# A change to a kernel

A Trainium2 kernel in Tile. Each change is traced through the code before it is run; then its result is given, and at the end why.

## The inputs

From the reference program:

~~~python
D_MODEL = 1024
BATCH = 1
SEQ = 256
DEPTH = 1
SSM_EXPAND = 2
D_INNER = SSM_EXPAND * D_MODEL
SSM_HEAD_DIM = 64
SSM_HEADS = D_INNER // SSM_HEAD_DIM
SSM_GROUPS = 4
D_STATE = 128
CONV_WIDTH = 4
SSD_CHUNK = 128
CONV_DIM = D_INNER + 2 * SSM_GROUPS * D_STATE
ATTN_HEADS = 16
KV_HEADS = 4
HEAD_DIM = 64
WINDOW = 128
N_EXPERTS = 32
TOP_K = 4
D_FF = D_MODEL
SWIGLU_LIMIT = 7.0
SWIGLU_ALPHA = 1.702
MOE_BLOCK = 256
N_BRANCHES = 2
LN_EPS = 1e-5
RMS_EPS = 1e-5
DEEPNORM_ALPHA = (2 * DEPTH) ** 0.25
DEEPNORM_BETA = (8 * DEPTH) ** -0.25
IN_SPLITS = (D_INNER, CONV_DIM, SSM_HEADS, ATTN_HEADS * HEAD_DIM, KV_HEADS * HEAD_DIM, KV_HEADS * HEAD_DIM, N_BRANCHES * D_MODEL)
IN_DIM = sum(IN_SPLITS)
V_SPLIT_INDEX = 5
kernel_name = 'hybrid_ssd_swa_moe_deepnorm'
~~~

The reference program's inputs, by name, type and shape:

~~~text
x: float32 [1, 256, 1024]
w_in: float32 [1, 1024, 8736]
conv_w: float32 [1, 4, 3072]
conv_b: float32 [1, 3072]
dt_bias: float32 [1, 32]
a_log: float32 [1, 32]
d_skip: float32 [1, 32]
ssm_norm_w: float32 [1, 2048]
w_ssm_out: float32 [1, 2048, 1024]
attn_sinks: float32 [1, 16]
w_attn_out: float32 [1, 1024, 1024]
b_gates: float32 [1, 2048]
w_mix_out: float32 [1, 1024, 1024]
ln1_g: float32 [1, 1024]
ln1_b: float32 [1, 1024]
w_router: float32 [1, 1024, 32]
b_router: float32 [1, 32]
w_gate_up: float32 [1, 32, 1024, 2048]
b_gate_up: float32 [1, 32, 2048]
w_down: float32 [1, 32, 1024, 1024]
b_down: float32 [1, 32, 1024]
ln2_g: float32 [1, 1024]
ln2_b: float32 [1, 1024]
~~~

## The kernel

This version passes the check below.

~~~python
import math
from contextlib import ExitStack
import concourse.bass as bass
import concourse.tile as tile
from concourse import mybir
from concourse._compat import with_exitstack
F = mybir.dt.float32
R = mybir.dt.float32r
I32 = mybir.dt.int32
AF = mybir.ActivationFunctionType
OP = mybir.AluOpType
AX = mybir.AxisListType
P = 128
D = 1024
NT = 256
KD = D // P
DI = 2048
NH = 32
NG = 4
NE = 32
CAP = 64
ALPHA = 2.0 ** 0.25
OFF_Z, OFF_XBC, OFF_DT, OFF_Q, OFF_K, OFF_V, OFF_G = 0, 2048, 5120, 5152, 6176, 6432, 6688
NEG = -1.0e30
NGRAN = 21
AH, LA = 8, 3
NATIVE = set()
TB = {"w1": 4, "w2": 5, "w4": 3}
@with_exitstack
def hybrid_layer(ctx, tc, x, w_in, conv_w, conv_b, dt_bias, a_log, d_skip, norm_w, w_ssm_out,
                 sinks, w_attn_out, b_gates, w_mix, ln1_g, ln1_b, w_router, b_router,
                 w_gate_up, b_gate_up, w_down, b_down, ln2_g, ln2_b, out, dbg=None, cap=CAP):
    nc = tc.nc
    dbg = dbg or {}
    ctx.enter_context(tc.manual_schedule())
    const = ctx.enter_context(tc.tile_pool(name="const", bufs=1))
    gran = ctx.enter_context(tc.tile_pool(name="gran", bufs=NGRAN))
    psum = ctx.enter_context(tc.tile_pool(name="psum", bufs=8, space=bass.MemoryType.PSUM))
    def gtile(name, dt=F):
        return gran.tile([P, 2048], dt, name=name, tag="g")
    def bank(name):
        return psum.tile([P, 512], F, name=name, tag="bank")
    def act(o, i, func=AF.Copy, **kw):
        return nc.scalar.activation(o, i, func, **kw)
    def tt(o, a, b, op):
        return nc.vector.tensor_tensor(o, a, b, op=op)
    def ts(o, a, s1, s2, op0, op1=None):
        if op1 is None:
            return nc.vector.tensor_scalar(o, a, s1, None, op0=op0)
        return nc.vector.tensor_scalar(o, a, s1, s2, op0=op0, op1=op1)
    def stt(o, a, s, b, op0, op1, **kw):
        return nc.vector.scalar_tensor_tensor(o, a, s, b, op0=op0, op1=op1, **kw)
    def mm(o, l, r, start, stop):
        return nc.tensor.matmul(o, l, r, start=start, stop=stop)
    def rows(ap, n, off=0):
        return bass.AP(tensor=ap.tensor, offset=ap.offset + off, ap=[[0, P], [1, n]])
    def sub_lo(lo, src, hi):
        tt(lo, src, hi.bitcast(F), OP.subtract)
    stream = []
    def add(ap, b):
        stream.append((ap, b))
    def w_cols(w, k0, nk, c0, nb):
        return w[0, k0 * P:(k0 + nk) * P, c0:c0 + nb].rearrange("(k p) n -> p k n", p=P)
    st = {"dma": 0, "split": 0, "ahead": 3, "la": 1}
    raws, splits = {}, {}
    def prefetch(upto):
        while st["dma"] < min(upto, len(stream)):
            i = st["dma"]
            ap, nb = stream[i]
            t = gtile(f"raw{i}")
            nc.sync.dma_start(t.rearrange("p (k n) -> p k n", n=nb), ap)
            raws[i] = t
            st["dma"] += 1
    native = set()
    def do_split(i):
        raw = raws.pop(i)
        if i in native:
            splits[i] = (raw,)
            return
        hi = gtile(f"whi{i}", R)
        lo = gtile(f"wlo{i}", R)
        act(hi, raw)
        sub_lo(lo, raw, hi)
        splits[i] = (hi, lo)
    def weights(i):
        prefetch(i + 1 + st["ahead"])
        while st["split"] <= min(i + st["la"], len(stream) - 1):
            do_split(st["split"])
            st["split"] += 1
        nb = stream[i][1]
        return tuple(t.rearrange("p (k n) -> p k n", n=nb) for t in splits.pop(i))
    S_V = len(stream)
    add(w_cols(w_in, 0, 8, OFF_V, 256), 256)
    S_XBC = len(stream)
    XBC_ORDER = [8, 9, 10, 11, 0, 1, 2, 3, 4, 5, 6, 7]
    for j in XBC_ORDER:
        add(w_cols(w_in, 0, 8, OFF_XBC + 256 * j, 256), 256)
    S_Q = len(stream)
    for j in range(4):
        add(w_cols(w_in, 0, 8, OFF_Q + 256 * j, 256), 256)
    S_K = len(stream)
    add(w_cols(w_in, 0, 8, OFF_K, 256), 256)
    S_G = len(stream)
    for j in range(8):
        add(w_cols(w_in, 0, 8, OFF_G + 256 * j, 256), 256)
    S_Z = len(stream)
    for g in range(4):
        for kh in range(2):
            add(w_cols(w_in, 4 * kh, 4, OFF_Z + 512 * g, 512), 512)
    S_AO = len(stream)
    for j in range(4):
        add(w_cols(w_attn_out, 0, 8, 256 * j, 256), 256)
    S_SO = len(stream)
    for j in range(4):
        for kh in range(2):
            add(w_cols(w_ssm_out, 8 * kh, 8, 256 * j, 256), 256)
    S_MIX = len(stream)
    for hf in range(2):
        for kh in range(2):
            add(w_cols(w_mix, 4 * kh, 4, 512 * hf, 512), 512)
    S_E = len(stream)
    slots = []
    for e in range(NE + 1):
        for kind, x_, w, c0 in (("g", e, w_gate_up, 0), ("d", e - 1, w_down, 0), ("l", e, w_gate_up, 1024)):
            if 0 <= x_ < NE:
                for kp in range(4):
                    if (kind, kp) in NATIVE:
                        native.add(len(stream))
                    slots.append((kind, x_, kp))
                    add(w[0, x_, 256 * kp:256 * (kp + 1), c0:c0 + 1024].rearrange("(k p) n -> p k n", p=P), 1024)
    front = ExitStack()
    work = front.enter_context(tc.tile_pool(name="work", bufs=2))
    xn = gtile("xn")
    xn3 = xn.rearrange("p (c d) -> p c d", d=D)
    nc.sync.dma_start(xn3, x[0].rearrange("(c p) d -> p c d", p=P))
    wdt = work.tile([P, KD, 32], F, name="wdt", tag="w1", bufs=TB["w1"])
    nc.sync.dma_start(wdt, w_in[0, :, OFF_DT:OFF_DT + 32].rearrange("(k p) n -> p k n", p=P))
    prefetch(3)
    cnat = work.tile([P, P], F, name="cnat", tag="w1", bufs=TB["w1"])
    nc.scalar.dma_start(cnat[0:96], conv_w[0].rearrange("t (b p) -> (t b) p", p=P))
    nc.scalar.dma_start(cnat[96:120], conv_b[0].rearrange("(b p) -> b p", p=P))
    dtb = work.tile([32, 1], F, name="dtb", bufs=1)
    nc.scalar.dma_start(dtb, dt_bias[0].rearrange("(p o) -> p o", o=1))
    alog = work.tile([P, 32], F, name="alog", bufs=1)
    nc.scalar.dma_start(alog, rows(a_log, 32))
    dsk = work.tile([P, 32], F, name="dsk", bufs=1)
    nc.scalar.dma_start(dsk, rows(d_skip, 32))
    snk = work.tile([P, 16], F, name="snk", bufs=1)
    nc.scalar.dma_start(snk, rows(sinks, 16))
    gnat = work.tile([16, P], F, name="gnat", tag="w1", bufs=TB["w1"])
    nc.scalar.dma_start(gnat, b_gates[0].rearrange("(b p) -> b p", p=P))
    bgn = gran.tile([32, 2048], F, name="bgn", tag="g")
    nc.scalar.dma_start(bgn, b_gate_up[0])
    jp = work.tile([P, P], F, name="jp", tag="w1", bufs=TB["w1"])
    nc.gpsimd.iota(jp, pattern=[[1, P]], base=0, channel_multiplier=-1,
                   allow_small_or_imprecise_dtypes=True)
    ident = const.tile([P, P], F, name="ident")
    ts(ident, jp, 0.0, None, OP.is_equal)
    tle = work.tile([P, P], F, name="tle", bufs=1)
    ts(tle, jp, 0.0, None, OP.is_ge)
    tgt = work.tile([P, P], F, name="tgt", bufs=1)
    ts(tgt, jp, 0.0, None, OP.is_lt)
    tgtr = work.tile([P, P], R, name="tgtr", bufs=1)
    ts(tgtr, jp, 0.0, None, OP.is_lt)
    slt = const.tile([P, P], F, name="slt")
    ts(slt, jp, 0.0, None, OP.is_gt)
    msk = work.tile([P, 2 * P], F, name="msk", bufs=1)
    ts(msk[:, 0:P], slt, NEG, None, OP.mult)
    ts(msk[:, P:2 * P], slt, 1.0, -NEG, OP.subtract, OP.mult)
    xh = gtile("xh", R).rearrange("p (k t) -> p k t", t=NT)
    xl = gtile("xl", R).rearrange("p (k t) -> p k t", t=NT)
    for kk in range(4):
        pb = bank(f"xt{kk}").rearrange("p (k c t) -> p k c t", k=2, c=2)
        for k2 in range(2):
            for c in range(2):
                nc.tensor.transpose(pb[:, k2, c], xn3[:, c, (2 * kk + k2) * P:(2 * kk + k2 + 1) * P], ident)
        v = pb.rearrange("p k c t -> p k (c t)")
        act(xh[:, 2 * kk:2 * kk + 2], v)
        sub_lo(xl[:, 2 * kk:2 * kk + 2], v, xh[:, 2 * kk:2 * kk + 2])
    pc = bank("pc")
    nc.tensor.transpose(pc[:, 0:120], cnat[0:120], ident[0:120, 0:120])
    nc.tensor.transpose(pc[:, 128:144], gnat, ident[0:16, 0:16])
    ccol = work.tile([P, 120], F, name="ccol", bufs=1)
    act(ccol, pc[:, 0:120])
    gcol = work.tile([P, 16], F, name="gcol", bufs=1)
    act(gcol, pc[:, 128:144])
    pg = bank("pgu")
    for b in range(16):
        nc.tensor.transpose(pg[:, 32 * b:32 * b + 32], bgn[:, P * b:P * (b + 1)], ident[0:32, 0:32])
    bgu = const.tile([P, 16, 32], F, name="bgu")
    pg3 = pg.rearrange("p (b e) -> p b e", e=32)
    act(bgu[:, 0:8], pg3[:, 0:8])
    ts(bgu[:, 8:16], pg3[:, 8:16], 1.0, None, OP.add)
    tasks = []
    def advance(n=1):
        for _ in range(n):
            while tasks:
                t = tasks.pop(0)
                try:
                    next(t)
                except StopIteration:
                    continue
                tasks.insert(min(len(tasks), st.get("window", 3) - 1), t)
                break
    def drain():
        while tasks:
            advance()
    def wstat(i, evac, slots=1):
        hi, lo = weights(i)
        for b in range(2):
            ps = bank(f"ws{i}_{b}")
            o = ps[:, 0:NT]
            s = slice(b * P, (b + 1) * P)
            for k in range(8):
                mm(o, hi[:, k, s], xh[:, k], k == 0, False)
                mm(o, hi[:, k, s], xl[:, k], False, False)
                mm(o, lo[:, k, s], xh[:, k], False, k == 7)
            evac(b, o)
            advance(slots)
    wdth = work.tile([P, KD, 32], R, name="wdth", tag="w1", bufs=TB["w1"])
    wdtl = work.tile([P, KD, 32], R, name="wdtl", tag="w1", bufs=TB["w1"])
    act(wdth, wdt)
    sub_lo(wdtl, wdt, wdth)
    pdt = bank("pdt")
    for k in range(8):
        mm(pdt[0:32, 0:NT], wdth[:, k], xh[:, k], k == 0, False)
        mm(pdt[0:32, 0:NT], wdth[:, k], xl[:, k], False, False)
        mm(pdt[0:32, 0:NT], wdtl[:, k], xh[:, k], False, k == 7)
    dtT = work.tile([32, NT], F, name="dtT", bufs=1)
    ts(dtT, pdt[0:32, 0:NT], dtb[:, 0:1], None, OP.add)
    kv_t = gtile("kv")
    kT = kv_t[:, 0:1024].rearrange("p (s b t) -> p s b t", s=2, b=2)
    vn = kv_t[:, 1024:1536].rearrange("p (c n) -> p c n", c=2)
    hi, lo = weights(S_V)
    pv = bank("pv").rearrange("p (c n) -> p c n", c=2)
    for c in range(2):
        cs = slice(c * P, (c + 1) * P)
        for k in range(8):
            mm(pv[:, c], xh[:, k, cs], hi[:, k], k == 0, False)
            mm(pv[:, c], xl[:, k, cs], hi[:, k], False, False)
            mm(pv[:, c], xh[:, k, cs], lo[:, k], False, k == 7)
    act(vn, pv)
    pdn = bank("pdn")
    for c in range(2):
        nc.tensor.transpose(pdn[:, 32 * c:32 * c + 32], dtT[:, c * P:(c + 1) * P], ident[0:32, 0:32])
    dtr = work.tile([P, 64], F, name="dtr", tag="s64", bufs=6)
    act(dtr, pdn[:, 0:64])
    def sm(name, n=64, dt=F):
        return work.tile([P, n], dt, name=name, bufs=1)
    u = work.tile([P, 64], F, name="sp_u", tag="s64", bufs=6)
    act(u, dtr, AF.Abs)
    act(u, u, AF.Exp, scale=-1.0)
    nega = sm("nega", 32)
    act(nega, alog, AF.Exp)
    den = work.tile([P, 64], F, name="sp_d", tag="s64", bufs=6)
    ts(den, u, 2.0, None, OP.add)
    nc.vector.reciprocal(den, den)
    s_ = work.tile([P, 64], F, name="sp_s", tag="s64", bufs=6)
    tt(s_, u, den, OP.mult)
    s2 = work.tile([P, 64], F, name="sp_s2", tag="s64", bufs=6)
    tt(s2, s_, s_, OP.mult)
    q_ = work.tile([P, 64], F, name="sp_q", tag="s64", bufs=6)
    ts(q_, s2, 1.0 / 17.0, None, OP.mult)
    for n in (15, 13, 11, 9, 7, 5, 3):
        stt(q_, q_, 1.0 / n, s2, OP.add, OP.mult)
    stt(q_, q_, 1.0, s_, OP.add, OP.mult)
    dtv = sm("dtv")
    ts(dtv, dtr, 0.0, None, OP.max)
    stt(dtv, q_, 2.0, dtv, OP.mult, OP.add)
    av = sm("av")
    dtv3 = dtv.rearrange("p (c h) -> p c h", c=2)
    stt(av.rearrange("p (c h) -> p c h", c=2), dtv3, -1.0,
        nega[:, None, :].to_broadcast([P, 2, 32]), OP.mult, OP.mult)
    avh = sm("avh", dt=R)
    avl = sm("avl", dt=R)
    nc.vector.tensor_copy(avh, av)
    sub_lo(avl, av, avh)
    BC = gtile("BC").rearrange("p (s g t) -> p s g t", s=2, g=4)
    xs = [gtile(f"xs{c}") for c in range(2)]
    xd = [gtile(f"xd{c}") for c in range(2)]
    pend = []
    def conv_block(blk, ps, dst):
        a = work.tile([P, NT], F, name="cacc", tag="w1", bufs=TB["w1"])
        w = [ccol[:, 24 * t + blk:24 * t + blk + 1] for t in range(4)]
        ts(a, ps, w[3], None, OP.mult)
        for t in (2, 1, 0):
            n = NT - (3 - t)
            stt(a[:, 3 - t:], ps[:, 0:n], w[t], a[:, 3 - t:], OP.mult, OP.add)
        act(dst, a, AF.Silu, bias=ccol[:, 96 + blk:97 + blk])
    def x_natural(j, xc):
        for c in range(2):
            pb = bank(f"xb{j}_{c}")
            for b in range(2):
                nc.tensor.transpose(pb[:, b * P:(b + 1) * P], xc[:, b, c * P:(c + 1) * P], ident)
            pv4 = pb[:, 0:256].rearrange("p (h d) -> p h d", d=64)
            hs = slice(4 * j, 4 * j + 4)
            cs = slice(256 * j, 256 * j + 256)
            tt(xs[c][:, cs].rearrange("p (h d) -> p h d", d=64), pv4,
               dtv3[:, c, hs].unsqueeze(2).to_broadcast([P, 4, 64]), OP.mult)
            tt(xd[c][:, cs].rearrange("p (h d) -> p h d", d=64), pv4,
               dsk[:, hs].unsqueeze(2).to_broadcast([P, 4, 64]), OP.mult)
    for n, j in enumerate(XBC_ORDER):
        if j < 8:
            xc = work.tile([P, 2, NT], F, name="xc", tag="w2", bufs=TB["w2"])
            def ev(b, ps, j=j, xc=xc):
                conv_block(2 * j + b, ps, xc[:, b])
        else:
            xc = None
            def ev(b, ps, j=j):
                s, g = divmod(2 * j + b - 16, 4)
                conv_block(2 * j + b, ps, BC[:, s, g])
        wstat(S_XBC + n, ev)
        if pend:
            x_natural(*pend.pop(0))
        if j < 8:
            pend.append((j, xc))
    cb_t = gtile("cbm")[:, 0:1536].rearrange("p (s g t) -> p s g t", s=3, g=4)
    Bn, cbm = cb_t[:, 0], [cb_t[:, 1], cb_t[:, 2]]
    eac = sm("eac", 32)
    dte = sm("dte", 32)
    state = {}
    def prep():
        pa = bank("pacum")
        mm(pa[:, 0:32], tle, av[:, 32:64], True, True)
        mm(pa[:, 32:64], tgt, av[:, 0:32], True, True)
        act(eac, pa[:, 0:32], AF.Exp)
        act(dte, pa[:, 32:64], AF.Exp)
        for c in range(2):
            cs = slice(c * P, (c + 1) * P)
            pb = bank(f"cb{c}").rearrange("p (g t) -> p g t", g=4)
            for g in range(4):
                mm(pb[:, g], BC[:, 0, g, cs], BC[:, 1, g, cs], True, True)
            tt(cbm[c], pb, tle[:, None, :].to_broadcast([P, 4, P]), OP.mult)
            yield
        pb = bank("bnat").rearrange("p (g t) -> p g t", g=4)
        for g in range(4):
            nc.tensor.transpose(pb[:, g], BC[:, 0, g, 0:P], ident)
        act(Bn, pb)
        yield
    def ssd(c, gs):
        for g in gs:
            ah = gtile(f"ah{c}{g}", R)
            ah4 = ah.rearrange("p (s h t) -> p s h t", s=2, h=8)
            hs = slice(32 * c + 8 * g, 32 * c + 8 * g + 8)
            for s, a_ in enumerate((avh, avl)):
                nc.gpsimd.tensor_tensor(ah4[:, s], a_[:, hs].bitcast(F).unsqueeze(2).to_broadcast([P, 8, P]),
                                        tle[:, None, :].to_broadcast([P, 8, P]), op=OP.mult)
            yield
            E = work.tile([P, 8, P], F, name="E", tag="w4", bufs=TB["w4"])
            for q in range(2):
                pb = bank(f"seg{c}{g}{q}").rearrange("p (h t) -> p h t", h=4)
                mm(pb, tgtr, ah4[:, 0, 4 * q:4 * q + 4], True, False)
                mm(pb, tgtr, ah4[:, 1, 4 * q:4 * q + 4], False, True)
                act(E[:, 4 * q:4 * q + 4], pb, AF.Exp)
            tt(E, E, cbm[c][:, g, None, :].to_broadcast([P, 8, P]), OP.mult)
            gcs = slice(512 * g, 512 * g + 512)
            if c == 1:
                yield
                po = bank(f"yo{g}")
                mm(po, BC[:, 1, g, P:2 * P], state[g], True, True)
                yt = work.tile([P, 512], F, name="yt", tag="w2", bufs=TB["w2"])
                tt(yt.rearrange("p (h d) -> p h d", d=64), po.rearrange("p (h d) -> p h d", d=64),
                   eac[:, 8 * g:8 * g + 8].unsqueeze(2).to_broadcast([P, 8, 64]), OP.mult)
                nc.gpsimd.tensor_tensor(xd[1][:, gcs], xd[1][:, gcs], yt, op=OP.add)
            yield
            py = bank(f"yd{c}{g}")
            for h in range(8):
                mm(py[:, 64 * h:64 * h + 64], E[:, h], xs[c][:, 512 * g + 64 * h:512 * g + 64 * h + 64], True, True)
            tt(xd[c][:, gcs], py, xd[c][:, gcs], OP.add)
            if c == 0:
                xe = work.tile([P, 512], F, name="xe", tag="w2", bufs=TB["w2"])
                nc.gpsimd.tensor_tensor(xe.rearrange("p (h d) -> p h d", d=64),
                                        xs[0][:, gcs].rearrange("p (h d) -> p h d", d=64),
                                        dte[:, 8 * g:8 * g + 8].unsqueeze(2).to_broadcast([P, 8, 64]), op=OP.mult)
                yield
                pst = bank(f"st{g}")
                mm(pst, Bn[:, g], xe, True, True)
                if g == 0:
                    state["t"] = gtile("state")
                state[g] = state["t"][:, gcs]
                act(state[g], pst)
            yield
    qT = gtile("qT").rearrange("p (b t) -> p b t", t=NT)
    att = {}
    def attention(kv, b):
        ns = 1 + b
        nk = ns * P
        srcs = [1, 0] if b else [0]
        sc = work.tile([P, 4, 256], F, name="sc", tag="w4", bufs=TB["w4"])
        pbs = [bank(f"s{kv}{b}{par}").rearrange("p (h n) -> p h n", h=2) for par in range(2)]
        for pr in range(2):
            for i, src in enumerate(srcs):
                for par in range(2):
                    rs = slice(64 * par, 64 * par + 64)
                    mm(pbs[par][:, pr, i * P:(i + 1) * P], qT[rs, 2 * kv + pr, b * P:(b + 1) * P],
                       kT[rs, (kv + par) % 2, kv // 2, src * P:(src + 1) * P], True, True)
        for par in range(2):
            stt(sc[:, 2 * par:2 * par + 2, 0:nk], pbs[par][:, :, 0:nk], 0.125,
                msk[:, None, 0:nk].to_broadcast([P, 2, nk]), OP.mult, OP.add)
        sv = snk[:, 4 * kv:4 * kv + 4].rearrange("p (a b) -> p b a", b=2)
        mx = work.tile([P, 4], F, name="mx", bufs=2)
        nc.vector.tensor_reduce(mx, sc[:, :, 0:nk], op=OP.max, axis=AX.X)
        mx2 = mx.rearrange("p (b a) -> p b a", b=2)
        tt(mx2, mx2, sv, OP.max)
        es = work.tile([P, 4], F, name="es", bufs=2)
        tt(es.rearrange("p (b a) -> p b a", b=2), sv, mx2, OP.subtract)
        ts(mx, mx, -1.0, None, OP.mult)
        sums = work.tile([P, 4], F, name="sums", bufs=2)
        for h in range(4):
            act(sc[:, h, 0:nk], sc[:, h, 0:nk], AF.Exp, bias=mx[:, h:h + 1], accum_out=sums[:, h:h + 1])
        act(es, es, AF.Exp)
        tt(sums, sums, es, OP.add)
        nc.vector.reciprocal(sums, sums)
        nc.gpsimd.tensor_tensor(sc[:, :, 0:nk], sc[:, :, 0:nk],
                                sums.unsqueeze(2).to_broadcast([P, 4, nk]), op=OP.mult)
        yield
        pts = []
        for i in range(ns):
            pb = bank(f"pt{kv}{b}{i}").rearrange("p (h t) -> p h t", h=4)
            for h in range(4):
                nc.tensor.transpose(pb[:, h], sc[:, h, i * P:(i + 1) * P], ident)
            pt = work.tile([P, 4, P], F, name="pt", tag="w2", bufs=TB["w2"])
            act(pt, pb)
            pts.append(pt)
        yield
        if "h" not in att:
            att["h"] = gtile("atth", R).rearrange("p (b t) -> p b t", t=NT)
            att["l"] = gtile("attl", R).rearrange("p (b t) -> p b t", t=NT)
        po = bank(f"ao{kv}{b}")[:, 0:256].rearrange("p (r t) -> p r t", r=2)
        for par in range(2):
            for i, src in enumerate(srcs):
                mm(po[64 * par:64 * par + 64], vn[:, src, 64 * kv:64 * kv + 64], pts[i][:, 2 * par:2 * par + 2],
                   i == 0, i == ns - 1)
        oh = att["h"][:, 2 * kv:2 * kv + 2, b * P:(b + 1) * P]
        ol = att["l"][:, 2 * kv:2 * kv + 2, b * P:(b + 1) * P]
        act(oh, po)
        sub_lo(ol, po, oh)
        yield
    def ev_q(j):
        def ev(b, ps):
            act(qT[:, 2 * j + b], ps)
        return ev
    def ev_k(b, ps):
        act(kT[:, 0, b], ps)
        nc.vector.tensor_copy(kT[0:64, 1, b], ps[64:128])
        nc.vector.tensor_copy(kT[64:128, 1, b], ps[0:64])
    st["window"] = 3
    tasks.append(prep())
    gts = []
    for n in range(5):
        i = S_Q + n
        if n < 4:
            wstat(i, ev_q(n), 1)
        else:
            wstat(i, ev_k, 2)
        if n == 0:
            while pend:
                x_natural(*pend.pop(0))
            drain()
            tasks.append(ssd(0, [0, 1]))
            tasks.append(ssd(0, [2, 3]))
    for c0 in ([0, 1], [2, 3]):
        tasks.append(ssd(1, c0))
    for b in range(2):
        for kv in range(4):
            tasks.append(attention(kv, b))
    for n in range(8):
        if n % 4 == 0:
            gts.append(gtile(f"gate{n}").rearrange("p (b t) -> p b t", t=NT))
        def ev_g(b, ps, n=n):
            ts(gts[n // 4][:, 2 * (n % 4) + b], ps, gcol[:, 2 * n + b:2 * n + b + 1], None, OP.add)
        wstat(S_G + n, ev_g, 2)
    nwb = gtile("nwb")
    nc.sync.dma_start(nwb, rows(norm_w, DI))
    ss = sm("ss", 8)
    for g in range(4):
        gcs = slice(512 * g, 512 * g + 512)
        pz = [bank(f"z{g}_{c}") for c in range(2)]
        for kh in range(2):
            hi, lo = weights(S_Z + 2 * g + kh)
            for c in range(2):
                cs = slice(c * P, (c + 1) * P)
                for k in range(4):
                    kk = 4 * kh + k
                    mm(pz[c], xh[:, kk, cs], hi[:, k], kk == 0, False)
                    mm(pz[c], xh[:, kk, cs], lo[:, k], False, False)
                    mm(pz[c], xl[:, kk, cs], hi[:, k], False, kk == 7)
                advance(2)
        if g == 0:
            drain()
            for t in gts:
                act(t, t, AF.Sigmoid)
        for c in range(2):
            sz = work.tile([P, 512], F, name="sz", tag="w2", bufs=TB["w2"])
            act(sz, pz[c], AF.Silu)
            tt(xd[c][:, gcs], xd[c][:, gcs], sz, OP.mult)
            act(sz, xd[c][:, gcs], AF.Square, accum_out=ss[:, 2 * g + c:2 * g + c + 1])
    def rstd(dst, var, n, scale, eps, tag):
        v = work.tile([P, n], F, name="rs_v" + tag, tag="rs_v", bufs=2)
        ts(v, var, scale, eps, OP.mult, OP.add)
        y = work.tile([P, n], F, name="rs_y" + tag, tag="rs_y", bufs=2)
        act(y, v, AF.Ln)
        act(y, y, AF.Exp, scale=-0.5)
        t = work.tile([P, n], F, name="rs_t" + tag, tag="rs_t", bufs=2)
        tt(t, y, y, OP.mult)
        tt(t, t, v, OP.mult)
        ts(t, t, -0.5, 1.5, OP.mult, OP.add)
        tt(dst, y, t, OP.mult)
    rst = sm("rst", 8)
    rstd(rst, ss, 8, 1.0 / 512, 1e-5, "z")
    yTh = [gtile(f"yth{i}", R).rearrange("p (b t) -> p b t", t=NT) for i in range(2)]
    yTl = [gtile(f"ytl{i}", R).rearrange("p (b t) -> p b t", t=NT) for i in range(2)]
    def y_t(g):
        gcs = slice(512 * g, 512 * g + 512)
        for c in range(2):
            stt(xd[c][:, gcs], xd[c][:, gcs], rst[:, 2 * g + c:2 * g + c + 1], nwb[:, gcs], OP.mult, OP.mult)
        for c in range(2):
            pb = bank(f"yt{g}{c}").rearrange("p (b t) -> p b t", b=4)
            for b in range(4):
                nc.tensor.transpose(pb[:, b], xd[c][:, 512 * g + b * P:512 * g + (b + 1) * P], ident)
            bs = slice(4 * (g % 2), 4 * (g % 2) + 4)
            cs = slice(c * P, (c + 1) * P)
            act(yTh[g // 2][:, bs, cs], pb)
            sub_lo(yTl[g // 2][:, bs, cs], pb, yTh[g // 2][:, bs, cs])
            yield
    for g in range(4):
        tasks.append(y_t(g))
    st["window"] = 1
    mrg = gtile("mrg").rearrange("p (b t) -> p b t", t=NT)
    for n in range(4):
        hi, lo = weights(S_AO + n)
        for b in range(2):
            ps = bank(f"ya{n}{b}")[:, 0:NT]
            s = slice(b * P, (b + 1) * P)
            for k in range(8):
                mm(ps, hi[:, k, s], att["h"][:, k], k == 0, False)
                mm(ps, hi[:, k, s], att["l"][:, k], False, False)
                mm(ps, lo[:, k, s], att["h"][:, k], False, k == 7)
            tt(mrg[:, 2 * n + b], ps, gts[1][:, 2 * n + b], OP.mult)
            advance(1)
    drain()
    mh = gtile("mh", R).rearrange("p (b t) -> p b t", t=NT)
    ml = gtile("ml", R).rearrange("p (b t) -> p b t", t=NT)
    for n in range(4):
        ps = [bank(f"yss{n}{b}")[:, 0:NT] for b in range(2)]
        for kh in range(2):
            hi, lo = weights(S_SO + 2 * n + kh)
            for b in range(2):
                s = slice(b * P, (b + 1) * P)
                for k in range(8):
                    mm(ps[b], hi[:, k, s], yTh[kh][:, k], kh == 0 and k == 0, False)
                    mm(ps[b], hi[:, k, s], yTl[kh][:, k], False, False)
                    mm(ps[b], lo[:, k, s], yTh[kh][:, k], False, kh == 1 and k == 7)
        for b in range(2):
            blk = 2 * n + b
            t = work.tile([P, NT], F, name="mg", tag="w1", bufs=TB["w1"])
            tt(t, ps[b], gts[0][:, blk], OP.mult)
            tt(mrg[:, blk], mrg[:, blk], t, OP.add)
            act(mh[:, blk], mrg[:, blk])
            sub_lo(ml[:, blk], mrg[:, blk], mh[:, blk])
    xr = gtile("xr").rearrange("p (c d) -> p c d", d=D)
    nc.sync.dma_start(xr, x[0].rearrange("(c p) d -> p c d", p=P))
    lnc = gtile("lnc").rearrange("p (s d) -> p s d", d=D)
    nc.sync.dma_start(lnc[:, 0], rows(ln1_g, D))
    nc.sync.dma_start(lnc[:, 1], rows(ln1_b, D))
    st["ahead"] = 8
    pm = [[bank(f"mix{c}{hf}") for hf in range(2)] for c in range(2)]
    for hf in range(2):
        for kh in range(2):
            hi, lo = weights(S_MIX + 2 * hf + kh)
            for c in range(2):
                cs = slice(c * P, (c + 1) * P)
                for k in range(4):
                    kk = 4 * kh + k
                    mm(pm[c][hf], mh[:, kk, cs], hi[:, k], kk == 0, False)
                    mm(pm[c][hf], mh[:, kk, cs], lo[:, k], False, False)
                    mm(pm[c][hf], ml[:, kk, cs], hi[:, k], False, kk == 7)
        for c in range(2):
            hs = slice(512 * hf, 512 * hf + 512)
            stt(xr[:, c, hs], xr[:, c, hs], ALPHA, pm[c][hf], OP.mult, OP.add)
    def layer_norm(dst, src, gb, c, tag):
        bs = work.tile([P, 2, 6], F, name="bs" + tag, tag="bs", bufs=2)
        for hf in range(2):
            nc.vector.bn_stats(bs[:, hf], src[hf])
        mv = work.tile([P, 2], F, name="mv" + tag, tag="mv", bufs=2)
        nc.vector.bn_aggr(mv, bs.rearrange("p a b -> p (a b)"))
        r = work.tile([P, 1], F, name="rr" + tag, tag="rr", bufs=2)
        rstd(r, mv[:, 1:2], 1, 1.0, 1e-5, tag)
        for hf in range(2):
            hs = slice(512 * hf, 512 * hf + 512)
            ts(dst[:, hs], src[hf], mv[:, 0:1], r, OP.subtract, OP.mult)
            tt(dst[:, hs], dst[:, hs], gb[:, 0, hs], OP.mult)
            tt(dst[:, hs], dst[:, hs], gb[:, 1, hs], OP.add)
    hn = xr
    for c in range(2):
        layer_norm(hn[:, c], [xr[:, c, 0:512], xr[:, c, 512:1024]], lnc, c, f"l1{c}")
    hh = gtile("hh", R).rearrange("p (c d) -> p c d", d=D)
    hl = gtile("hl", R).rearrange("p (c d) -> p c d", d=D)
    for c in range(2):
        act(hh[:, c], hn[:, c])
        sub_lo(hl[:, c], hn[:, c], hh[:, c])
    if "h" in dbg:
        nc.sync.dma_start(dbg["h"].rearrange("(c p) d -> p c d", p=P), hn)
        nc.sync.dma_start(out[0, 0:128], hn[:, 0])
        front.close()
        return
    wr = gtile("wr")
    wr3 = wr[:, 0:256].rearrange("p (k e) -> p k e", e=32)
    nc.sync.dma_start(wr3, w_router[0].rearrange("(k p) e -> p k e", p=P))
    br = wr[:, 256:288]
    nc.sync.dma_start(br, rows(b_router, 32))
    bd = wr[0:32, 1024:2048]
    nc.sync.dma_start(bd, b_down[0])
    ia = work.tile([P, P], F, name="ia", tag="w1", bufs=TB["w1"])
    ts(ia, ident, ALPHA, None, OP.mult)
    po = [[psum.tile([P, 512], F, name=f"out{c}{hf}", tag="bank") for hf in range(2)] for c in range(2)]
    hT = gtile("hT").rearrange("p (k t) -> p k t", t=NT)
    for c in range(2):
        for k4 in range(2):
            pb = bank(f"ht{c}{k4}").rearrange("p (k t) -> p k t", k=4)
            for k in range(4):
                nc.tensor.transpose(pb[:, k], hn[:, c, (4 * k4 + k) * P:(4 * k4 + k + 1) * P], ident)
            if k4:
                act(hT[:, 4 * k4:4 * k4 + 4, c * P:(c + 1) * P], pb)
            else:
                nc.vector.tensor_copy(hT[:, 4 * k4:4 * k4 + 4, c * P:(c + 1) * P], pb)
    lg = work.tile([P, 2, 32], F, name="lg", tag="s64", bufs=6)
    gw = const.tile([P, 2, 32], F, name="gw")
    posm = const.tile([P, 2, 32], F, name="posm")
    mk = work.tile([P, 2, 32], F, name="mk", tag="s64", bufs=6)
    for c in range(2):
        pl = bank(f"lg{c}")[:, 0:32]
        for k in range(8):
            mm(pl, hT[:, k, c * P:(c + 1) * P], wr3[:, k], k == 0, k == 7)
        tt(lg[:, c], pl, br, OP.add)
    for c in range(2):
        for hf in range(2):
            mm(po[c][hf], ia, hn[:, c, 512 * hf:512 * hf + 512], True, False)
    for c in range(2):
        t8 = work.tile([P, 8], F, name="t8", bufs=2)
        nc.vector.max(t8, lg[:, c])
        nm = work.tile([P, 1], F, name="nm", bufs=2)
        ts(nm, t8[:, 0:1], -1.0, None, OP.mult)
        nc.vector.memset(t8[:, 4:8], 3.0e38)
        rp = work.tile([P, 32], F, name="rp", tag="s64", bufs=6)
        nc.vector.match_replace(rp, t8, lg[:, c], -3.0e38)
        ts(mk[:, c], rp, -2.9e38, None, OP.is_le)
        ex = work.tile([P, 32], F, name="ex", tag="s64", bufs=6)
        act(ex, lg[:, c], AF.Exp, bias=nm)
        sw = work.tile([P, 1], F, name="sw", bufs=2)
        stt(ex, ex, 1.0, mk[:, c], OP.mult, OP.mult, accum_out=sw)
        nc.vector.reciprocal(sw, sw)
        ts(gw[:, c], ex, sw, None, OP.mult)
    ones = work.tile([P, P], F, name="ones", tag="w1", bufs=TB["w1"])
    nc.vector.memset(ones, 1.0)
    pp = bank("pos").rearrange("p (c e) -> p c e", e=32)
    mm(pp[:, 0], slt, mk[:, 0], True, True)
    mm(pp[:, 1], ones, mk[:, 0], True, False)
    mm(pp[:, 1], slt, mk[:, 1], False, True)
    mm(pp[:, 2], ones, mk[:, 0], True, False)
    mm(pp[:, 2], ones, mk[:, 1], False, True)
    stt(posm, pp[:, 0:2], 1.0, mk, OP.add, OP.mult)
    ts(posm, posm, -1.0, None, OP.add)
    cnt = const.tile([1, 1], F, name="cnt")
    nc.vector.tensor_reduce(cnt, pp[0:1, 2], op=OP.max, axis=AX.X)
    cnti = const.tile([1, 1], I32, name="cnti")
    nc.vector.tensor_copy(cnti, cnt)
    gwT = work.tile([32, NT], F, name="gwT", tag="w1", bufs=TB["w1"])
    pgt = bank("gwT")
    for c in range(2):
        nc.tensor.transpose(pgt[0:32, c * P:(c + 1) * P], gw[:, c], ident)
    act(gwT, pgt[0:32, 0:NT])
    for c in range(2):
        for hf in range(2):
            mm(po[c][hf], gwT[:, c * P:(c + 1) * P], bd[:, 512 * hf:512 * hf + 512], False, False)
    front.close()
    mo = ctx.enter_context(tc.tile_pool(name="mo", bufs=2))
    io64 = mo.tile([P, 2, 64], F, name="io64", bufs=1)
    nc.gpsimd.iota(io64, pattern=[[0, 2], [1, 64]], base=0, channel_multiplier=0,
                   allow_small_or_imprecise_dtypes=True)
    ii = mo.tile([P, 64], F, name="ii", bufs=1)
    tt(ii, ident[:, 0:64], ident[:, 64:128], OP.add)
    if cap < 64:
        nc.vector.memset(io64[:, :, cap:], -5.0)
    st["ahead"], st["la"] = AH, LA
    XG, acts, hgs = {}, {}, {}
    events = {}
    def at(n, fn, pre=True):
        events.setdefault((n, pre), []).append(fn)
    def fire(n, pre):
        for fn in events.pop((n, pre), []):
            fn()
    def gather(n, j):
        G2 = mo.tile([P, 2, 2, 64], R, name="G2", bufs=1)
        for c in range(2):
            tt(G2[:, c], io64, posm[:, c, 2 * j:2 * j + 2].unsqueeze(2).to_broadcast([P, 2, 64]), OP.is_equal)
        XG[j] = gtile(f"xg{j}", R).rearrange("p (e k s) -> p e k s", e=2, k=16)
        def unit(kq, n):
            pb = bank(f"xg{j}{kq}").rearrange("p (q n) -> p q n", q=4)
            for k in range(2):
                kk = slice((2 * kq + k) * P, (2 * kq + k + 1) * P)
                for s, h_ in enumerate((hh, hl)):
                    for c in range(2):
                        mm(pb[:, 2 * k + s], h_[:, c, kk], G2[:, c], c == 0, c == 1)
            ev = lambda: act(XG[j][:, :, 4 * kq:4 * kq + 4].rearrange("p e q s -> p q e s"),
                             pb.rearrange("p q (e s) -> p q e s", e=2))
            ev() if n is None else at(n + 1, ev)
        for kq, o in enumerate((1, 2, 5, 6)):
            if n is None:
                unit(kq, None)
            else:
                at(n + o, lambda kq=kq, o=o: unit(kq, n + o), pre=False)
    def evac(banks):
        r = []
        for hf in range(2):
            t = mo.tile([P, 512], F, name="gu", bufs=4)
            act(t, banks[hf])
            r.append(t)
        return r
    def fold(gu, name):
        pb = bank(name).rearrange("p (b s) -> p b s", b=8)
        for b in range(8):
            mm(pb[:, b], gu[b // 4][:, (b % 4) * P:(b % 4 + 1) * P], ii, True, True)
        return pb
    def done_g(n, e, banks):
        gu = []
        at(n + 1, lambda: gu.extend(evac(banks)))
        def f():
            pb = fold(gu, f"fg{e}")
            g = mo.tile([P, 8, 64], F, name="hg", bufs=2)
            tt(g, pb, bgu[:, 0:8, e:e + 1].to_broadcast([P, 8, 64]), OP.add)
            ts(g, g, 7.0, None, OP.min)
            hgs[e] = g
        at(n + 1, f, pre=False)
        at(n + 3, lambda: act(hgs[e], hgs[e], AF.Silu, scale=1.702))
    def done_l(n, e, banks):
        gu = []
        def f():
            pb = fold(gu, f"fl{e}")
            t = mo.tile([P, 8, 64], F, name="hl", bufs=1)
            tt(t, pb, bgu[:, 8:16, e:e + 1].to_broadcast([P, 8, 64]), OP.add)
            ts(t, t, 8.0, -6.0, OP.min, OP.max)
            stt(t, hgs.pop(e), 1.0 / 1.702, t, OP.mult, OP.mult)
            a = mo.tile([P, 8, 2, 64], R, name="ac", bufs=2)
            nc.vector.tensor_copy(a[:, :, 0], t)
            sub_lo(a[:, :, 1], t, a[:, :, 0])
            acts[e] = a.rearrange("p b s n -> p b (s n)")
        if e == NE - 1:
            gu.extend(evac(banks))
            f()
        else:
            at(n + 1, lambda: gu.extend(evac(banks)))
            at(n + 1, f, pre=False)
    def scale_rows(n, e):
        gg = [mo.tile([P, 2, 64], F, name="gg", bufs=2) for c in range(2)]
        S = mo.tile([P, NT], F, name="S", bufs=2)
        for c in range(2):
            ts(gg[c], io64, posm[:, c, e:e + 1], gw[:, c, e:e + 1], OP.is_equal, OP.mult)
        def f():
            pb = bank(f"S{e}")[:, 0:NT]
            for c in range(2):
                nc.tensor.transpose(pb[:, c * P:(c + 1) * P], gg[c], ident)
            at(n + 2, lambda: act(S, pb))
        at(n + 1, f, pre=False)
        return S
    def done_d(n, e, banks, S):
        y = []
        last = e == NE - 1
        def f():
            for c in range(2):
                for hf in range(2):
                    mm(po[c][hf], S[:, c * P:(c + 1) * P], y[hf], False, last)
        if last:
            y.extend(evac(banks))
            f()
        else:
            at(n + 1, lambda: y.extend(evac(banks)))
            at(n + 2, f, pre=False)
    gather(None, 0)
    cur = None
    for n, (kind, e, kp) in enumerate(slots):
        fire(n, True)
        if kind == "g":
            lhs = lambda k: XG[e // 2][:, e % 2, 4 * kp + 2 * k:4 * kp + 2 * k + 2].rearrange("p a s -> p (a s)")
        elif kind == "l":
            lhs = lambda k: XG[e // 2][:, e % 2, 4 * kp + 2 * k:4 * kp + 2 * k + 2].rearrange("p a s -> p (a s)")
        else:
            lhs = lambda k: acts[e][:, 2 * kp + k]
        if kp == 0:
            cur = [bank(f"{kind}{e}{hf}") for hf in range(2)]
            if kind == "g" and e % 2 and e + 1 < NE:
                gather(n, e // 2 + 1)
            if kind == "d":
                S = scale_rows(n, e)
        w = weights(S_E + n)
        for k in range(2):
            for hf in range(2):
                cs = slice(512 * hf, 512 * hf + 512)
                f_, l_ = kp == 0 and k == 0, kp == 3 and k == 1
                if len(w) == 1:
                    mm(cur[hf], lhs(k).bitcast(F), w[0][:, k, cs], f_, l_)
                else:
                    mm(cur[hf], lhs(k), w[0][:, k, cs], f_, False)
                    mm(cur[hf], lhs(k), w[1][:, k, cs], False, l_)
        fire(n, False)
        if kp == 3:
            if kind == "g":
                done_g(n, e, cur)
            elif kind == "l":
                done_l(n, e, cur)
            else:
                done_d(n, e, cur, S)
    lnd = gtile("lnd").rearrange("p (s d) -> p s d", d=D)
    nc.sync.dma_start(lnd[:, 0], rows(ln2_g, D))
    nc.sync.dma_start(lnd[:, 1], rows(ln2_b, D))
    res = gtile("res").rearrange("p (c d) -> p c d", d=D)
    work = mo
    for c in range(2):
        layer_norm(res[:, c], po[c], lnd, c, f"l2{c}")
        nc.sync.dma_start(out[0, c * P:(c + 1) * P], res[:, c])
_INS = ['x', 'w_in', 'conv_w', 'conv_b', 'dt_bias', 'a_log', 'd_skip', 'ssm_norm_w', 'w_ssm_out', 'attn_sinks',
        'w_attn_out', 'b_gates', 'w_mix_out', 'ln1_g', 'ln1_b', 'w_router', 'b_router', 'w_gate_up', 'b_gate_up',
        'w_down', 'b_down', 'ln2_g', 'ln2_b']
_OUTS = [((1, 256, 1024), 'float32')]
def kernel(**inputs):
    import numpy as _np
    import concourse.bacc as _bacc
    import concourse.tile as _tile
    from concourse import mybir as _mybir
    from concourse.bass_utils import run_bass_kernel_spmd as _run
    nc = _bacc.Bacc("TRN2", target_bir_lowering=False, num_devices=1)
    arrays, args = {}, []
    for name in _INS:
        a = _np.ascontiguousarray(inputs[name])
        arrays[f"in_{name}_dram"] = a
        args.append(nc.dram_tensor(f"in_{name}_dram", a.shape, _mybir.dt.from_np(a.dtype), kind="ExternalInput").ap())
    for i, (shape, dtype) in enumerate(_OUTS):
        dt = _mybir.dt.from_np(_np.dtype(dtype))
        args.append(nc.dram_tensor(f"out_{i}_dram", shape, dt, kind="ExternalOutput").ap())
    with _tile.TileContext(nc) as tc:
        hybrid_layer(tc, *args)
    r = _run(nc, [arrays], core_ids=[0])
    got = tuple(r.results[0][f"out_{i}_dram"] for i in range(len(_OUTS)))
    return got[0]
~~~

## The check

Each version is built for the chip and then run in the instruction-level simulator with its race detector on. The run must end, and the outputs must be finite and agree with the reference within bounds. A version can fail by a data race, a semaphore race, a deadlock, NaN or inf, wrong values, a read of memory that it has not written, or a refusal by the build. The simulator fills memory that was never written with NaN and refuses most reads of bytes that still belong to an earlier tile. Tile gives a tile its slot at its first write; tiles of one tag take their slots in the order in which the code first writes them, while other ready work may be reordered; a deadlock over slots is found when the kernel is built. The race detector takes semaphore waits and drains, with what follows from them, as order. Queue order serves between TensorE's matmuls and transposes, except in the row-tile case below; on another engine it does not order a compute instruction's write after an earlier compute instruction's read, whatever the distance. It also counts as data races, when nothing orders them, two engines on one PSUM bank and 32-partition quadrant, reads included; two matmuls from different row tiles of one tiling mode into one bank and quadrant; and two Pool instructions in which different Q7 cores both read or both write the same 16 partitions, the cores being counted from each operand's start partition. A wait on an engine's compute instruction covers its earlier compute instructions. Most reads of SBUF or PSUM bytes last written under another tensor's name are refused, padding included.

## Change 1, to the kernel above

~~~diff
--- before.py
+++ after.py
@@ -25,6 +25,7 @@
 NGRAN = 21
 AH, LA = 8, 3
 NATIVE = set()
+EH, EL = 8, 3
 TB = {"w1": 4, "w2": 5, "w4": 3}
 @with_exitstack
 def hybrid_layer(ctx, tc, x, w_in, conv_w, conv_b, dt_bias, a_log, d_skip, norm_w, w_ssm_out,
@@ -776,16 +777,98 @@
         else:
             at(n + 1, lambda: y.extend(evac(banks)))
             at(n + 2, f, pre=False)
+    def overflow():
+        ns = (NT - cap) // 2
+        def two(name):
+            return gtile(name)[:, 0:16 * ns].rearrange("p (s k n) -> p s k n", s=2, n=ns)
+        def one(name, shape):
+            return mo.tile(shape, F, name=name, bufs=1)
+        xg, sg, aa = two("oxg"), two("osg"), two("oaa")
+        rw = [gtile(f"oraw{i}").rearrange("p (k n) -> p k n", n=1024) for i in range(2)]
+        ev = gtile("oev").rearrange("p (s n) -> p s n", s=2)
+        bk = [bank(f"obk{i}") for i in range(4)]
+        ios, ecnt, oneh = one("ios", [P, 2, ns]), one("ecnt", [P, 1]), one("oneh", [P, 32])
+        pe, scr, be = one("pe", [P, 4]), one("scr", [P, 16, 32]), one("be", [P, 16])
+        gs, Ss = one("ogs", [P, 2, 2, ns]), one("oS", [P, 2, NT])
+        nc.gpsimd.iota(ios, pattern=[[ns, 2], [1, ns]], base=cap, channel_multiplier=0,
+                       allow_small_or_imprecise_dtypes=True)
+        nc.vector.memset(ecnt, 0.0)
+        def big(w, c0, lhs, ei):
+            for kp in range(4):
+                raw = rw[kp % 2]
+                nc.sync.dma_start(raw, w[0, bass.ds(ei, 1), 256 * kp:256 * (kp + 1), c0:c0 + 1024].rearrange(
+                    "o (k p) n -> p (o k) n", p=P))
+                for k in range(2):
+                    for s in range(2):
+                        for hf in range(2):
+                            mm(bk[2 * s + hf][0:ns], lhs[:, s, 2 * kp + k], raw[:, k, 512 * hf:512 * hf + 512],
+                               kp == 0 and k == 0, kp == 3 and k == 1)
+            for s in range(2):
+                for hf in range(2):
+                    act(ev[0:ns, s, 512 * hf:512 * hf + 512], bk[2 * s + hf][0:ns])
+        def flip(o, bias):
+            for s in range(2):
+                for b4 in range(2):
+                    pb = bk[2 * s + b4][:, 0:4 * ns].rearrange("p (k n) -> p k n", n=ns)
+                    for b in range(4):
+                        nc.tensor.transpose(pb[:, b], ev[0:ns, s, (4 * b4 + b) * P:(4 * b4 + b + 1) * P],
+                                            ident[0:ns, 0:ns])
+                    tt(o[:, s, 4 * b4:4 * b4 + 4], pb,
+                       be[:, bias + 4 * b4:bias + 4 * b4 + 4].unsqueeze(2).to_broadcast([P, 4, ns]), OP.add)
+        cv = nc.values_load(cnti[0:1, 0:1], min_val=0, max_val=NT)
+        with tc.If(cv > cap):
+            with tc.For_i(0, NE, 1) as ei:
+                ts(oneh, io64[:, 0, 0:32], ecnt[:, 0:1], None, OP.is_equal)
+                for c in range(2):
+                    stt(scr[:, 0], posm[:, c], 1.0, oneh, OP.mult, OP.mult, accum_out=pe[:, c:c + 1])
+                    stt(scr[:, 1], gw[:, c], 1.0, oneh, OP.mult, OP.mult, accum_out=pe[:, 2 + c:3 + c])
+                tt(scr, bgu, oneh[:, None, :].to_broadcast([P, 16, 32]), OP.mult)
+                nc.vector.tensor_reduce(be, scr, op=OP.add, axis=AX.X)
+                for s in range(2):
+                    for c in range(2):
+                        ts(gs[:, 0, c], ios[:, s], pe[:, c:c + 1], None, OP.is_equal)
+                        ts(gs[:, 1, c], gs[:, 0, c], pe[:, 2 + c:3 + c], None, OP.mult)
+                    for k4 in range(2):
+                        pb = bk[k4][:, 0:4 * ns].rearrange("p (k n) -> p k n", n=ns)
+                        for k in range(4):
+                            kk = slice((4 * k4 + k) * P, (4 * k4 + k + 1) * P)
+                            for c in range(2):
+                                mm(pb[:, k], hh[:, c, kk].bitcast(F), gs[:, 0, c], c == 0, False)
+                                mm(pb[:, k], hl[:, c, kk].bitcast(F), gs[:, 0, c], False, c == 1)
+                        act(xg[:, s, 4 * k4:4 * k4 + 4], pb)
+                    for c in range(2):
+                        nc.tensor.transpose(bk[2][0:ns, c * P:(c + 1) * P], gs[:, 1, c], ident)
+                    act(Ss[0:ns, s], bk[2][0:ns, 0:NT])
+                big(w_gate_up, 0, xg, ei)
+                flip(sg, 0)
+                ts(sg, sg, 7.0, None, OP.min)
+                act(sg, sg, AF.Silu, scale=1.702)
+                big(w_gate_up, 1024, xg, ei)
+                flip(aa, 8)
+                ts(aa, aa, 8.0, -6.0, OP.min, OP.max)
+                ts(sg, sg, 1.0 / 1.702, None, OP.mult)
+                tt(aa, aa, sg, OP.mult)
+                big(w_down, 0, aa, ei)
+                for s in range(2):
+                    for c in range(2):
+                        for hf in range(2):
+                            mm(po[c][hf], Ss[0:ns, s, c * P:(c + 1) * P], ev[0:ns, s, 512 * hf:512 * hf + 512],
+                               False, False)
+                ts(ecnt, ecnt, 1.0, None, OP.add)
     gather(None, 0)
     cur = None
     for n, (kind, e, kp) in enumerate(slots):
         fire(n, True)
+        if n >= len(slots) - 8:
+            st["ahead"], st["la"] = EH, EL
         if kind == "g":
             lhs = lambda k: XG[e // 2][:, e % 2, 4 * kp + 2 * k:4 * kp + 2 * k + 2].rearrange("p a s -> p (a s)")
         elif kind == "l":
             lhs = lambda k: XG[e // 2][:, e % 2, 4 * kp + 2 * k:4 * kp + 2 * k + 2].rearrange("p a s -> p (a s)")
         else:
             lhs = lambda k: acts[e][:, 2 * kp + k]
+        if kind == "d" and e == NE - 1 and kp == 0:
+            overflow()
         if kp == 0:
             cur = [bank(f"{kind}{e}{hf}") for hf in range(2)]
             if kind == "g" and e % 2 and e + 1 < NE:
~~~

### Trace

1. The hunks, in order.
   - Constants `EH, EL = 8, 3`, the same values as `AH, LA = 8, 3`.
   - A new closure `overflow()`. It takes six tiles of tag "g" (oxg, osg, oaa, oraw0, oraw1, oev), four of tag "bank" (obk0-3), and single-buffer tiles in `mo` (ios, ecnt, oneh, pe, scr, be, ogs, oS). It reads `cnti`, `posm`, `gw`, `bgu`, `io64`, `ident`, `hh` and `hl`, and adds into `po` under `If(cv > cap)` and a `For_i` of 32 trips.
   - In the slot loop, for `n >= len(slots) - 8`, ahead and la are set again.
   - `overflow()` is called once, at slot d31, kp 0, before `cur` and `scale_rows`.

2. Slot numbers. Each expert has g, d and l groups of 4, so there are 384 slots. Expert 31 has g at 368-371, then d30 at 372-375, l31 at 376-379 and d31 at 380-383. The new assignment from n = 376 writes 8 and 3, which are already there. Prefetch and split order do not change, so that hunk closes.

3. Does the "g" tag run out of slots? The call comes at n = 380 before `weights(S_E + 380)`. The previous call, for 379, prefetched everything and split up to 382. Live are hi/lo of 380, 381 and 382 (6), raw 383 (1), and now hh and hl (2), which is 9. XG[15] had its last read in l31. Six new tiles make 15. After the block hi/lo of 383 bring 17, and lnd and res 19 even if nothing is released. NGRAN is 21.

4. hh and hl used to end with the last gather, called at g29. Do they now squeeze the slots between? With trip i: splits i..i+3 are 8, raws i+4..i+8 are 5, hh/hl 2, XG at most 2 while a gather runs, giving 17, plus a raw being split. The same residents stood during every earlier gather, and after the last gather XG only shrinks. In tag order the new tiles come after raw 383 and before the hi/lo of 383. None needs a release that lies behind the block. No cycle forms.

5. PSUM slots: `po` holds 4 of 8 banks and obk0-3 want the other 4. Which banks could still be pending at n = 380? `done_l` for e = 31 takes the branch `if e == NE - 1: gu.extend(evac(banks)); f()`, so l31 and fl31 are finished in program order at 379. `done_d` for 30 evacuates at 376 and adds at 377. The S30 transpose is at 373 and its copy at 375. `done_g` for 31 folds at 372. Nothing with a bank is left in `events`, and `cur` for d31 is allocated after the call. Four free banks are enough. The later d31 and S31 banks wait for obk readers that come earlier in the code. It closes.

6. SBUF bytes, since this is near the limit. New tiles in `mo`, padded to 32 B: ios 768, ecnt 32, oneh 128, pe 32, scr 2048, be 64, ogs 1536, oS 2048, in all 6656. Existing `mo`: io64 512, ii 256, G2 1024, gu 8192, hg 4096, hl 2048, ac 8192, gg 1024, S 2048, norm scratch about 448, in all 27840. Together 34496. gran is 21 x 8192 = 172032, and const about 3648. The sum is 210176 against about 212,800 (the Trainium skill's SBUF page leaves about 208 KiB).
   The margin is about 2,600 B. A second measure is the `work` pool that `mo` replaces. Its w1 4096, w2 10240, w4 12288 and s64 1536 make 28160, and its singles and small pairs add about 6784, so about 34944. That pool fitted beside the same gran and const, and `front.close()` precedes `mo`. 34496 is below 34944, so space closes.

7. Shapes with cap = 64: ns = 96. `gtile(name)[:, 0:1536]` splits into s = 2, k = 8, n = 96. `bk[k4][:, 0:4 * ns]` is 384 fp32 columns, inside one 512-column bank. In `big`, the stationary operand is [128, 96], the moving one [128, 512], the output 96 partitions. The final adds have K = 96, output 128 x 512, into `po`. Transposes of `ev[0:96, 128]` use `ident[0:96, 0:96]` and give [128, 96]. Transposes of `gs[:, 1, c]` give [96, 128] in `bk[2][0:ns, ...]`, 256 columns. All are in bounds and start at partition 0.

8. Operand types. Matmul pairs are fp32 on both sides: `hh[...].bitcast(F)` with gs, xg/aa with raw, Ss with ev. The GpSimd work is one iota into SBUF, no PSUM. VectorE `tt` in `flip` has one PSUM input, `pb`, and one SBUF input. The SBUF pairs all start in quadrant 0. Sync issues the weight load to SBUF: `bass.ds(ei, 1)` gives an "o" dimension of 1, and "(o k)" is then 2, matching raw [P, 2, 1024]. No dtype cast occurs, so HWDGE is allowed.

9. has_written. In the gather, `c == 0` starts each 96-column group and the group completes before the next begins. The clear removes bits, not data, so the finished columns stay. In `big`, each of the four banks has one open group and one start. The adds into `po` use start False, and the bits of those four banks were set by `mm(po[c][hf], ia, hn..., True, False)`. No other matmul writes a start into them. All row positions begin at 0, so no row-tile pair appears.

10. First-write questions. Trip 0: `ecnt` is memset before the block, oneh is written from io64 and ecnt, then pe, scr, be, gs, xg and Ss in order. `scr[:, 0]` and `scr[:, 1]` are overwritten by the full `tt(scr, bgu, ...)` before the reduce. Ss and ev are read only in rows 0:96, the rows written. io64 columns 0:32 keep 0..31, as cap is 64 and the -5.0 memset is skipped. Trip 16 has ecnt = 16 and ei = 16, trip 31 has 31 and 31. The two counters step together.

11. Arithmetic if taken. ios holds 64..255. posm is -1 for unselected tokens, so the match picks only positions 64 and above. The main path covers 0..63, so no token is counted twice. The gate is min 7, then silu with scale 1.702. The linear part is bounded by 8 and -6, with the +1 already in bgu. The product is scaled by 1/1.702, as in `done_l`. Down biases were added through gwT, so none is missing.

12. Is it taken at all? `cnti` comes from the maximum of the per-expert counts. The passing kernel covers only positions below 64, so an expert above 64 would have lost tokens there. The likely run skips the block. On the skip path, `po` receives nothing and no later instruction reads any o-tile. The values equal the earlier ones.

13. Control flow. `cnti` is written by VectorE under its own name, long before `values_load`. The bounds 0 and 256 hold, since a count cannot exceed NT. Tiles first written inside the If include oraw, oxg and obk. Each is written before its reads in every trip, so reuse across the back edge needs no carried value except ecnt and po, both first written outside. Tile's loop back edge is a full barrier by default, and it schedules an If as one unit. How `manual_schedule` treats that unit is not printed, so nothing is claimed from it.

14. Weighing. No fault was met. The riskiest new access is the accumulation into `po` and reuse of the four remaining banks inside the conditional. It is closed by the immediate branch `if e == NE - 1` in `done_l`, which leaves four banks free, and by `False, False` on the matmuls. The remaining risk is in the build of the If with its loop and in the margin of about 2,600 B, which the earlier `work` pool size supports. The forecast is a pass.

Verdict before the run: it passes the check (chance of passing: 82 in 100).

### Result

The version passed the check.

## Why change 1 passed

A near version deadlocked:

~~~text
DeadlockException: Deadlock detected!
Tile oxg0_11930 (needed by I-11897, BassTileConditionalBlock from kernel.py::781) is waiting for a slot of tag 'g' of pool 'gran' (bufs=21); only 9 of that tag's slots are held (by hh_3823, hl_3824, raw433_11784, whi430_11816, whi431_11832, whi432_11844, wlo430_11817, wlo431_11833, wlo432_11845), but this control-flow block can't start until as many are free as its body uses.
If the tiles on a line above must be live at the same time, raise bufs= for their tag or give some of them another tag.
  line 932, in kernel: with _tile.TileContext(nc) as tc:
~~~

From that version to this one (the hunks that bear on the fault; 4 others are left out):

~~~diff
--- before.py
+++ after.py
@@ -778,32 +779,56 @@
             at(n + 2, f, pre=False)
     def overflow():
+        ns = (NT - cap) // 2
+        def two(name):
+            return gtile(name)[:, 0:16 * ns].rearrange("p (s k n) -> p s k n", s=2, n=ns)
+        def one(name, shape):
+            return mo.tile(shape, F, name=name, bufs=1)
+        xg, sg, aa = two("oxg"), two("osg"), two("oaa")
+        rw = [gtile(f"oraw{i}").rearrange("p (k n) -> p k n", n=1024) for i in range(2)]
+        ev = gtile("oev").rearrange("p (s n) -> p s n", s=2)
+        bk = [bank(f"obk{i}") for i in range(4)]
+        ios, ecnt, oneh = one("ios", [P, 2, ns]), one("ecnt", [P, 1]), one("oneh", [P, 32])
+        pe, scr, be = one("pe", [P, 4]), one("scr", [P, 16, 32]), one("be", [P, 16])
+        gs, Ss = one("ogs", [P, 2, 2, ns]), one("oS", [P, 2, NT])
+        nc.gpsimd.iota(ios, pattern=[[ns, 2], [1, ns]], base=cap, channel_multiplier=0,
+                       allow_small_or_imprecise_dtypes=True)
+        nc.vector.memset(ecnt, 0.0)
+        def big(w, c0, lhs, ei):
+            for kp in range(4):
+                raw = rw[kp % 2]
+                nc.sync.dma_start(raw, w[0, bass.ds(ei, 1), 256 * kp:256 * (kp + 1), c0:c0 + 1024].rearrange(
+                    "o (k p) n -> p (o k) n", p=P))
+                for k in range(2):
+                    for s in range(2):
+                        for hf in range(2):
+                            mm(bk[2 * s + hf][0:ns], lhs[:, s, 2 * kp + k], raw[:, k, 512 * hf:512 * hf + 512],
+                               kp == 0 and k == 0, kp == 3 and k == 1)
+            for s in range(2):
+                for hf in range(2):
+                    act(ev[0:ns, s, 512 * hf:512 * hf + 512], bk[2 * s + hf][0:ns])
+        def flip(o, bias):
+            for s in range(2):
+                for b4 in range(2):
+                    pb = bk[2 * s + b4][:, 0:4 * ns].rearrange("p (k n) -> p k n", n=ns)
+                    for b in range(4):
+                        nc.tensor.transpose(pb[:, b], ev[0:ns, s, (4 * b4 + b) * P:(4 * b4 + b + 1) * P],
+                                            ident[0:ns, 0:ns])
+                    tt(o[:, s, 4 * b4:4 * b4 + 4], pb,
+                       be[:, bias + 4 * b4:bias + 4 * b4 + 4].unsqueeze(2).to_broadcast([P, 4, ns]), OP.add)
         cv = nc.values_load(cnti[0:1, 0:1], min_val=0, max_val=NT)
         with tc.If(cv > cap):
-            ns = (NT - cap) // 2
-            ios = mo.tile([P, 2, ns], F, name="ios", bufs=1)
-            nc.gpsimd.iota(ios, pattern=[[ns, 2], [1, ns]], base=cap, channel_multiplier=0,
-                           allow_small_or_imprecise_dtypes=True)
-            ecnt = mo.tile([P, 1], F, name="ecnt", bufs=1)
-            nc.vector.memset(ecnt, 0.0)
             with tc.For_i(0, NE, 1) as ei:
-                oneh = mo.tile([P, 32], F, name="oneh", bufs=1)
                 ts(oneh, io64[:, 0, 0:32], ecnt[:, 0:1], None, OP.is_equal)
-                pe = mo.tile([P, 4], F, name="pe", bufs=1)
-                scr = mo.tile([P, 16, 32], F, name="scr", bufs=1)
                 for c in range(2):
                     stt(scr[:, 0], posm[:, c], 1.0, oneh, OP.mult, OP.mult, accum_out=pe[:, c:c + 1])
                     stt(scr[:, 1], gw[:, c], 1.0, oneh, OP.mult, OP.mult, accum_out=pe[:, 2 + c:3 + c])
-                be = mo.tile([P, 16], F, name="be", bufs=1)
                 tt(scr, bgu, oneh[:, None, :].to_broadcast([P, 16, 32]), OP.mult)
                 nc.vector.tensor_reduce(be, scr, op=OP.add, axis=AX.X)
-                xg, Ss = [], []
                 for s in range(2):
-                    gs = mo.tile([P, 2, 2, ns], F, name=f"gs{s}", bufs=1)
                     for c in range(2):
                         ts(gs[:, 0, c], ios[:, s], pe[:, c:c + 1], None, OP.is_equal)
                         ts(gs[:, 1, c], gs[:, 0, c], pe[:, 2 + c:3 + c], None, OP.mult)
-                    xg_s = gtile(f"oxg{s}")[:, 0:8 * ns].rearrange("p (k n) -> p k n", n=ns)
                     for k4 in range(2):
-                        pb = bank(f"ox{s}{k4}")[:, 0:4 * ns].rearrange("p (k n) -> p k n", n=ns)
+                        pb = bk[k4][:, 0:4 * ns].rearrange("p (k n) -> p k n", n=ns)
                         for k in range(4):
                             kk = slice((4 * k4 + k) * P, (4 * k4 + k + 1) * P)
@@ -811,59 +836,23 @@
                                 mm(pb[:, k], hh[:, c, kk].bitcast(F), gs[:, 0, c], c == 0, False)
                                 mm(pb[:, k], hl[:, c, kk].bitcast(F), gs[:, 0, c], False, c == 1)
-                        act(xg_s[:, 4 * k4:4 * k4 + 4], pb)
-                    xg.append(xg_s)
-                    pb = bank(f"oS{s}")
+                        act(xg[:, s, 4 * k4:4 * k4 + 4], pb)
                     for c in range(2):
-                        nc.tensor.transpose(pb[0:ns, c * P:(c + 1) * P], gs[:, 1, c], ident)
-                    S = mo.tile([P, NT], F, name=f"oS{s}", bufs=1)
-                    act(S[0:ns], pb[0:ns, 0:NT])
-                    Ss.append(S)
-                def big(w, c0, lhs, name):
-                    bk = [[bank(f"o{name}{s}{hf}") for hf in range(2)] for s in range(2)]
-                    for kp in range(4):
-                        raw = gtile(f"o{name}{kp}").rearrange("p (k n) -> p k n", n=1024)
-                        nc.sync.dma_start(raw, w[0, bass.ds(ei, 1), 256 * kp:256 * (kp + 1), c0:c0 + 1024].rearrange(
-                            "o (k p) n -> p (o k) n", p=P))
-                        for k in range(2):
-                            for s in range(2):
-                                for hf in range(2):
-                                    mm(bk[s][hf][0:ns], lhs[s][:, 2 * kp + k], raw[:, k, 512 * hf:512 * hf + 512],
-                                       kp == 0 and k == 0, kp == 3 and k == 1)
-                    r = []
-                    for s in range(2):
-                        t = gtile(f"oe{name}{s}")
-                        for hf in range(2):
-                            act(t[0:ns, 512 * hf:512 * hf + 512], bk[s][hf][0:ns])
-                        r.append(t)
-                    return r
-                def flip(t, bias, name):
-                    o = gtile("of" + name)[:, 0:8 * ns].rearrange("p (k n) -> p k n", n=ns)
-                    for b4 in range(2):
-                        pb = bank(f"of{name}{b4}")[:, 0:4 * ns].rearrange("p (k n) -> p k n", n=ns)
-                        for b in range(4):
-                            nc.tensor.transpose(pb[:, b], t[0:ns, (4 * b4 + b) * P:(4 * b4 + b + 1) * P], ident[0:ns, 0:ns])
-                        tt(o[:, 4 * b4:4 * b4 + 4], pb,
-                           be[:, bias + 4 * b4:bias + 4 * b4 + 4].unsqueeze(2).to_broadcast([P, 4, ns]), OP.add)
-                    return o
-                gl = big(w_gate_up, 0, xg, "g")
-                sg = []
-                for s in range(2):
-                    o = flip(gl[s], 0, f"g{s}")
-                    ts(o, o, 7.0, None, OP.min)
-                    act(o, o, AF.Silu, scale=1.702)
-                    sg.append(o)
-                ll = big(w_gate_up, 1024, xg, "l")
-                aa = []
-                for s in range(2):
-                    o = flip(ll[s], 8, f"l{s}")
-                    ts(o, o, 8.0, -6.0, OP.min, OP.max)
-                    ts(sg[s], sg[s], 1.0 / 1.702, None, OP.mult)
-                    tt(o, o, sg[s], OP.mult)
-                    aa.append(o)
-                yy = big(w_down, 0, aa, "d")
+                        nc.tensor.transpose(bk[2][0:ns, c * P:(c + 1) * P], gs[:, 1, c], ident)
+                    act(Ss[0:ns, s], bk[2][0:ns, 0:NT])
+                big(w_gate_up, 0, xg, ei)
+                flip(sg, 0)
+                ts(sg, sg, 7.0, None, OP.min)
+                act(sg, sg, AF.Silu, scale=1.702)
+                big(w_gate_up, 1024, xg, ei)
+                flip(aa, 8)
+                ts(aa, aa, 8.0, -6.0, OP.min, OP.max)
+                ts(sg, sg, 1.0 / 1.702, None, OP.mult)
+                tt(aa, aa, sg, OP.mult)
+                big(w_down, 0, aa, ei)
                 for s in range(2):
                     for c in range(2):
                         for hf in range(2):
-                            mm(po[c][hf], Ss[s][0:ns, c * P:(c + 1) * P], yy[s][0:ns, 512 * hf:512 * hf + 512], False, False)
+                            mm(po[c][hf], Ss[0:ns, s, c * P:(c + 1) * P], ev[0:ns, s, 512 * hf:512 * hf + 512],
+                               False, False)
                 ts(ecnt, ecnt, 1.0, None, OP.add)
     gather(None, 0)
~~~

The place that could break is the slot demand of the conditional block. The rule comes from the message: a control-flow block "can't start until as many are free as its body uses". In the near version only 9 'g' slots are held, so 12 of 21 are free, but its body names 24 new such tiles: two `oxg`, twelve raw tiles (four per `big`, three calls), six `oe` tiles and four from `flip`. The nine holders are all read in the block or behind it, so none frees its slot before it; the build finds a deadlock, and no program exists to reach a chip.

The passing version declares six 'g' tiles once, before the If: `xg, sg, aa = two("oxg"), two("osg"), two("oaa")`, two `rw` and `ev`. They are rewritten inside the loop, with `raw = rw[kp % 2]`, `flip(sg, 0)` and `flip(aa, 8)`. With the same 9 residents, 9 + 6 = 15 fits in 21.

PSUM follows suit: the near body names 26 banks and the new one reuses `bk`, four tiles, beside the four of `po`. The message names only tag 'g'; whether the banks would also have been refused is not shown. Whether any of the four hunks left out was also needed is not shown.

The trace in hindsight. The forecast was right. Step 3 decided it: its residents (6 split tiles, one raw, `hh` and `hl`) are the nine that the near message lists, and six more make 15 of 21. It did not state that a block can't start until as many slots are free as its body uses, and steps 13 and 14 left the block's treatment open and ranked the banks as riskier. Step 5 is false in "its copy at 375": `scale_rows` gets n = 372 and uses `at(n + 2`, so the copy fires at 374; the bank is still free by 380. Step 12's "The likely run skips the block" is a guess. The pass settles that the If and loop build and that space suffices, not whether the block's arithmetic was ever executed.

To carry over. When a Tile conditional block or a loop inside it gains tiles, and tiles read only behind it hold slots of the same tag, count every new tile of that tag that its body uses and compare the total with the slots free when the block starts, not with what is live at one moment inside it. Declaring a few tiles and rewriting them in the body keeps that count down.
